# A change to a kernel

A Trainium2 kernel in Tile for eight cores. Each change is traced through the code before it is run; then its result is given, and at the end why.

## The inputs

From the reference program:

~~~python
D_MODEL = 2048
BATCH = 1
SEQ = 512
DEPTH = 1
CHUNK = 64
ATTN_WINDOW = 128
WINDOW_CHUNKS = ATTN_WINDOW // CHUNK
HEAD_DIM = 64
N_Q_HEADS = D_MODEL // (2 * HEAD_DIM)
N_KV_HEADS = 2
Q_PER_KV = N_Q_HEADS // N_KV_HEADS
ATTN_WIDTH = N_Q_HEADS * HEAD_DIM
KV_WIDTH = N_KV_HEADS * HEAD_DIM
POOL_WINDOWS = (2, 4, 8, 16)
POOL_WIDTH = D_MODEL // 2
N_POOL_GROUPS = len(POOL_WINDOWS)
POOL_GROUP = POOL_WIDTH // N_POOL_GROUPS
IN_WIDTH = ATTN_WIDTH + 2 * KV_WIDTH + POOL_WIDTH + 2 * D_MODEL
PEER_HEADS = 8
N_KEYS = 128
N_EXPERTS = N_KEYS * N_KEYS
PEER_QUERY_DIM = 256
PEER_HALF = PEER_QUERY_DIM // 2
PEER_TOPK = 16
PEER_TOKEN_BLOCK = 128
N_MOD = 6
RMS_EPS = 1e-6
kernel_name = "chunk_causal_hybrid_swa_pool_peer_block"
_drawn_inputs = setup_float32
def setup_float32(seed: int = 0) -> dict:
    key = jax.random.key(0)
    ks = jax.random.split(key, 20)
    f32 = jnp.float32
    L, D = DEPTH, D_MODEL
    def nrm(k, shape, scale):
        return jax.random.normal(k, shape, f32) * scale
    return {
        "x": nrm(ks[0], (BATCH, SEQ, D), 1.0),
        "c": nrm(ks[1], (BATCH, D), 1.0),
        "w_ada": nrm(ks[2], (L, D, N_MOD * D), 0.5 * D ** -0.5),
        "b_ada": nrm(ks[3], (L, N_MOD * D), 0.01),
        "norm1_g": 1.0 + nrm(ks[4], (L, D), 0.05),
        "w_in": nrm(ks[5], (L, D, IN_WIDTH), D ** -0.5),
        "q_norm_g": 1.0 + nrm(ks[6], (L, HEAD_DIM), 0.05),
        "k_norm_g": 1.0 + nrm(ks[7], (L, HEAD_DIM), 0.05),
        "attn_sinks": nrm(ks[8], (L, N_Q_HEADS), 1.0),
        "pool_group_w": nrm(ks[9], (L, N_POOL_GROUPS, POOL_GROUP, POOL_GROUP), POOL_GROUP ** -0.5),
        "pool_scale": 1.0 + nrm(ks[10], (L, POOL_WIDTH), 0.1),
        "w_branch_attn": nrm(ks[11], (L, ATTN_WIDTH, D), ATTN_WIDTH ** -0.5),
        "w_branch_pool": nrm(ks[12], (L, POOL_WIDTH, D), POOL_WIDTH ** -0.5),
        "w_out": nrm(ks[13], (L, D, D), D ** -0.5),
        "norm2_g": 1.0 + nrm(ks[14], (L, D), 0.05),
        "w_query": nrm(ks[15], (L, D, PEER_HEADS * PEER_QUERY_DIM), D ** -0.5),
        "sub_keys": nrm(ks[16], (L, PEER_HEADS, 2, N_KEYS, PEER_HALF), PEER_HALF ** -0.5),
        "expert_down": nrm(ks[17], (L, N_EXPERTS, D), D ** -0.5),
        "expert_up": nrm(ks[18], (L, N_EXPERTS, D), (PEER_HEADS * PEER_TOPK) ** -0.5),
    }
def setup_float32(seed=0):
    import zlib
    import numpy as np
    out = dict(_drawn_inputs(seed))
    spreads = {}
    factors = {'b_ada': 8.0,
     'norm1_g': 6.721,
     'q_norm_g': 8.0,
     'k_norm_g': 8.0,
     'attn_sinks': 8.0,
     'pool_scale': 3.853,
     'norm2_g': 8.0,
     'w_query': 3.842,
     'sub_keys': 3.865,
     'expert_down': 4.283,
     'expert_up': 3.845}
    for name, (base, spread) in spreads.items():
        noise = np.random.default_rng([zlib.crc32(name.encode()), seed]).standard_normal(out[name].shape)
        drawn = base * np.exp(spread * noise) if base else spread * noise
        out[name] = __import__('jax').numpy.asarray(drawn.astype(out[name].dtype))
    for name, factor in factors.items():
        out[name] = (out[name] * factor).astype(out[name].dtype)
    return out
def setup_inputs():
    return {k: jnp.asarray(v).astype(jnp.bfloat16) for k, v in setup_float32(0).items()}
~~~

## The kernel

This version passes the check below. Parts that the changes do not touch are left out, as marked.

~~~python
import numpy as np
from concourse import mybir
import concourse.bass as bass
AF = mybir.ActivationFunctionType
ALU = mybir.AluOpType
AX = mybir.AxisListType
bf = mybir.dt.bfloat16
f16 = mybir.dt.float16
f32 = mybir.dt.float32
u16 = mybir.dt.uint16
RG = [list(range(8))]
EPS = 1e-6
NWT = 18
NNAT = 3
def input_shard_spec():
    c8 = ("core_a", "core_b", "hbm")
    return {
        "expert_down": (None, c8, None),
        "expert_up": (None, c8, None),
        "sub_keys": (None, c8, None, None, None),
        "attn_sinks": (None, c8),
        "w_branch_attn": (None, None, c8),
        "w_branch_pool": (None, None, c8),
        "w_out": (None, None, c8),
        "w_query": (None, None, c8),
        "norm2_g": (None, c8),
    }
def core_table():
    tab = np.zeros((8, 128, 24), np.float32)
    for r in range(8):
        w = 2 ** (r // 2 + 1)
        for k in range(4):
            tab[r, :, k] = 1.0 if 2 ** k < w else 0.0
        tab[r, :, 4] = 1.0 / w
        for t in range(16):
            tab[r, :, 8 + t] = w / min(t + 1, w)
    return tab
def kernel(tc, ins, outs):
    nc = tc.nc
    V, A, G, T, S = nc.vector, nc.scalar, nc.gpsimd, nc.tensor, nc.sync
    pid = S.partition_id()
    apid = A.partition_id()
    gpid = G.partition_id()
    def pace(ins, ev):
        tc.add_manual_dep(ins.ins, ev.ins.name, mybir.DependencyInfo(mybir.DependencyClass.Sync, mybir.DependencyReason.DATA),
                          reason="pace")
    pool_ordered = [True]
    def exchange(out, inp, **pat):
        with tc.collective(replica_groups=RG, shared_outs=[out], sems=1) as cc:
            (recv,) = cc.sems
            inc = cc.remote_dma_broadcast_einops(out, inp, remote_sem=recv, **pat)
            m = G.memset(P0.tile([1, 1], f32, name="mark", tag="mark", bufs=24)[:], 0.0)
            if not pool_ordered[0]:
                tc.keep_in_program_order(m)
            cc.wait_inc(recv, inc, acquire=[out])
        return m
    def gather(out, inp, pat):
        return exchange(out, inp, repeat=pat)
    def a2a(out, inp, pat):
        return exchange(out, inp, rearrange=pat)
    ET = mybir.EngineType
    with tc.sbuf_pool(name="p0", bufs=1) as P0, tc.psum_pool(name="ps", bufs=2) as PS:
        def acc(name="acc"):
            return PS.tile([128, 512], f32, name=name, tag="acc", bufs=4)
        def tpp(dt=bf, n=1024):
            return PS.tile([128, n], dt, name="tp", tag="tp", bufs=2)
        def smp(name="smp", shape=(128, 512)):
            return PS.tile(list(shape), f32, name=name, tag="sm", bufs=2)
        def rsqrt(out, in_, scale=1.0):
            A.activation(out=out, in_=in_, func=AF.Sqrt, bias=epst[0:out.shape[0]], scale=scale)
            V.reciprocal(out, out)
        evac_n = [0]
        def evac(out, in_):
            evac_n[0] += 1
            if evac_n[0] % 2:
                V.tensor_copy(out, in_)
            else:
                A.copy(out, in_)
        def wt(name):
            return P0.tile([128, 8, 256], bf, name=name, tag="wt", bufs=NWT)
        def load(out, in_, ev=None):
            d = S.dma_start(out=out, in_=in_)
            if ev is not None:
                pace(d, ev)
        def wload(name, src, ev=None):
            ts = []
            for f in range(2):
                t = wt(name)
                load(t[:], src[:, 8 * f:8 * f + 8, :], ev)
                ts.append(t)
            return ts
        wada_src = ins["w_ada"][0].rearrange("(k p) c -> p k c", p=128)
        def ada_load(c, ev=None):
            return wload("ada", wada_src[:, :, bass.ds(pid * 256 + 2048 * c, 256)], ev)
        dsrc = ins["expert_down"][0].rearrange("(b p) d -> p b d", p=128)
        usrc = ins["expert_up"][0].rearrange("(b p) d -> p b d", p=128)
        nats, dT = [], []
        def down_load(n, ev=None):
            for _ in range(n):
                nat = P0.tile([128, 2048], bf, name="nat", tag="nat", bufs=NNAT)
                load(nat[:], dsrc[:, len(nats), :], ev)
                nats.append(nat)
        def down_block():
            nat = nats[len(dT)]
            t = P0.tile([128, 16, 128], bf, name="dT", tag="wt", bufs=NWT)
            for q in range(2):
                tp = tpp()
                for j in range(8):
                    k = 8 * q + j
                    T.transpose(tp[:, 128 * j:128 * j + 128], nat[:, 128 * k:128 * k + 128], identb[:])
                evac(t[:, 8 * q:8 * q + 8, :].rearrange("p a e -> p (a e)"), tp[:])
            dT.append(t)
        def hx(t, k):
            return t[:, :, k, :]
        identb = P0.tile([128, 128], bf, name="identb")
        identh = P0.tile([128, 128], f16, name="identh")
        ones1b = P0.tile([128, 1], bf, name="ones1b")
        iotaE = P0.tile([128, 128, 16], f16, name="iotaE")
        iota16 = P0.tile([128, 16], f16, name="iota16")
        x1T = P0.tile([128, 2, 512], f32, name="x1T")
        modv = P0.tile([128, 12], f32, name="modv")
        vecT = P0.tile([128, 64], f32, name="vecT")
        vecT2 = P0.tile([128, 32], f32, name="vecT2")
        sc2 = P0.tile([128, 16, 2], f16, name="sc2")
        dg2 = P0.tile([128, 2, 128], f16, name="dg2")
        epst = P0.tile([128, 1], f32, name="epst")
        dummy = P0.tile([1, 1], f32, name="dummy")
        skT = P0.tile([128, 2, 128], bf, name="skT")
        hT = P0.tile([128, 8, 16, 64], f16, name="hT", tag="xT_h2g", bufs=1)
        def mod_chunk(c, t, vt):
            mp = smp("modp", (128, 2, 2))
            for h in range(2):
                for k in range(16):
                    T.matmul(mp[:, h, :], lhsT=t[k // 8][:, k % 8, 128 * h:128 * h + 128], rhs=sc2[:, k, :],
                             start=(k == 0), stop=(k == 15))
            tmp = P0.tile([128, 2], f32, name="modtmp", bufs=2)
            V.tensor_tensor(out=tmp[:], in0=mp[:, :, 0], in1=vt, op=ALU.add)
            V.tensor_tensor(out=modv[:, 2 * c:2 * c + 2], in0=mp[:, :, 1], in1=tmp[:], op=ALU.add)
        with tc.sbuf_pool(name="p1", bufs=1) as P1, \
                tc.manual_schedule(engines={ET.SP, ET.PE, ET.DVE, ET.Activation, ET.Pool}):
            def t2k(name, shape=(128, 512), dt=f32):
                return P1.tile(list(shape), dt, name=name, tag="t2k", bufs=7)
            win = ins["w_in"][0].rearrange("(k p) c -> p k c", p=128)
            xs = P1.tile([64, 2048], bf, name="xs", tag="xs_gat")
            vec = P1.tile([64, 128], bf, name="vec")
            V.memset(vec[:], 0.0)
            V.memset(epst[:], EPS)
            V.memset(identb[:], 0.0)
            load(xs[:], ins["x"][0, bass.ds(pid * 64, 64), :])
            A.dma_start(out=vec[0:16, :], in_=ins["c"][0].rearrange("(a b) -> a b", b=128))
            A.dma_start(out=vec[16:32, :], in_=ins["norm1_g"][0].rearrange("(a b) -> a b", b=128))
            for c in range(2):
                A.dma_start(out=vec[36 + 2 * c:38 + 2 * c, :],
                            in_=ins["b_ada"][0, bass.ds(apid * 256 + 2048 * c, 256)].rearrange("(a b) -> a b", b=128))
            ada = [ada_load(0), ada_load(1)]
            wkv = wload("wkv", win[:, :, 1024:1280])
            G.affine_select(out=identb[:], in_=identb[:], compare_op=ALU.not_equal, fill=1.0, base=0,
# ... lines 158 to 160 left out
            onesf = P1.tile([128, 128], f32, name="onesf")
            V.memset(onesf[:], 1.0)
            vec2 = P1.tile([32, 128], bf, name="vec2")
            V.memset(vec2[:], 0.0)
            hsel = P1.tile([128, 128], f32, name="hsel")
# ... lines 166 to 168 left out
            identf = P1.tile([128, 128], f32, name="identf")
# ... lines 170 to 172 left out
            tabt = P1.tile([128, 24], f32, name="tabt")
            G.dma_start(out=tabt[:], in_=ctab[bass.ds(gpid, 1)].rearrange("a p k -> (a p) k"))
            sinkr = P1.tile([1, 2], bf, name="sinkr")
            G.dma_start(out=sinkr[:], in_=ins["attn_sinks"][:, :])
            qkg = P1.tile([2, 128], bf, name="qkg")
# ... lines 178 to 180 left out
            selT = P1.tile([128, 128], f32, name="selT")
# ... lines 182 to 184 left out
            pws = [P1.tile([128, 528], f32, name=f"pw{i}") for i in range(3)]
# ... lines 186 to 193 left out
            silu = P1.tile([128, 16], f32, name="silu")
            ssq = P1.tile([64, 1], f32, name="ssq")
            junk = t2k("junk", (64, 1024), bf)
            ssq2 = P1.tile([64, 2], f32, name="ssq2")
# ... lines 198 to 204 left out
            dgr = P1.tile([64, 64], f32, name="dgr")
# ... lines 206 to 208 left out
            rr = P1.tile([128, 64], f32, name="rr")
# ... lines 210 to 216 left out
            mg1 = P1.tile([128, 8, 4], f32, name="mg1")
# ... lines 218 to 221 left out
            gs1 = P1.tile([128, 16], f32, name="gs1")
            V.scalar_tensor_tensor(out=gs1[:].rearrange("p (r h) -> p r h", h=2), in0=mg1[:, :, 2:4], scalar=1.0,
                                   in1=vecT[:, 16:32].rearrange("p (r h) -> p r h", h=2), op0=ALU.add, op1=ALU.mult)
            hi = P1.tile([128, 16, 64], f16, name="hi", tag="hl_wbp")
# ... lines 226 to 238 left out
            hkv = P1.tile([128, 16, 2, 64], f16, name="hkv", tag="hkv_wc")
# ... lines 240 to 245 left out
            qkT = P1.tile([128, 2], f32, name="qkT")
            V.tensor_copy(qkT[:], qkp[:, 0:2])
            gqk = P1.tile([128, 1], f32, name="gqk")
            V.scalar_tensor_tensor(out=gqk[:], in0=qkT[:, 0:1], scalar=0.125, in1=qkT[:, 1:2], op0=ALU.mult, op1=ALU.mult)
            sink2 = P1.tile([1, 2], f32, name="sink2")
            V.tensor_copy(sink2[:], sinkr[:])
            sinkrow = P1.tile([1, 128], f32, name="sinkrow")
# ... lines 253 to 255 left out
            sink = P1.tile([128, 1], f32, name="sink")
# ... lines 257 to 261 left out
            zv = P1.tile([128, 128], f32, name="zv")
            zk2 = P1.tile([128, 2, 2, 64], f32, name="zk2")
# ... lines 264 to 270 left out
            kvs = P1.tile([128, 8, 96], f32, name="kvs", tag="kvs_pT")
            ksq = P1.tile([128, 2, 64], f32, name="ksq")
# ... lines 273 to 275 left out
            aq, ap_ = acc("aq"), acc("ap_")
            def mm_q(k0, k1):
                for k in range(k0, k1):
                    T.matmul(aq[:], lhsT=wqp[k // 8][:, k % 8, 0:128], rhs=hx(hT, k), start=(k == 0), stop=(k == 15))
            def mm_p(k0, k1):
                for k in range(k0, k1):
                    T.matmul(ap_[:], lhsT=wqp[k // 8][:, k % 8, 128:256], rhs=hx(hT, k), start=(k == 0), stop=(k == 15))
# ... lines 283 to 285 left out
            rk = P1.tile([128, 2, 64], f32, name="rk")
# ... lines 287 to 290 left out
            kvr = P1.tile([128, 8, 96], f32, name="kvr")
# ... lines 292 to 300 left out
            wbp = P1.tile([128, 8, 256], bf, name="wbp", tag="hl_wbp")
# ... lines 302 to 307 left out
            vw = P1.tile([128, 8, 64], f16, name="vw")
# ... lines 309 to 327 left out
            rq = P1.tile([128, 8], f32, name="rq")
# ... lines 329 to 338 left out
            mx = P1.tile([128, 8], f32, name="mx")
# ... lines 340 to 343 left out
            nmx = P1.tile([128, 8], f32, name="nmx")
            V.tensor_scalar(out=nmx[:], in0=mx[:], scalar1=sink[:], scalar2=-1.0, op0=ALU.max, op1=ALU.mult)
            A.activation(out=dummy[:], in_=epst[0:1, :], func=AF.Exp)
            pr = P1.tile([128, 8, 128], f16, name="pr")
            ls = P1.tile([128, 8], f32, name="ls")
            es = P1.tile([128, 8], f32, name="es")
# ... lines 350 to 355 left out
            cur = pws[0]
            def pool_step(k, cur):
                nxt = pws[1 + k % 2]
                st = 2 ** k
                V.scalar_tensor_tensor(out=nxt[:, 16:528], in0=cur[:, 16 - st:528 - st], scalar=tabt[:, k:k + 1],
                                       in1=cur[:, 16:528], op0=ALU.mult, op1=ALU.add)
                return nxt
            V.tensor_tensor(out=ls[:], in0=ls[:], in1=es[:], op=ALU.add)
            V.reciprocal(ls[:], ls[:])
            ags = []
            def mm_gate(i, k0, k1):
                if k0 == 0:
                    ags.append(acc("ag"))
                for k in range(k0, k1):
                    T.matmul(ags[i][:], lhsT=wg[i // 2][k // 8][:, k % 8, 128 * (i % 2):128 * (i % 2) + 128], rhs=hx(hT, k),
                             start=(k == 0), stop=(k == 15))
            mm_gate(0, 0, 16)
            ptp = tpp(f16)
            pT = P1.tile([128, 8, 128], f16, name="pT", tag="kvs_pT")
            for n in range(8):
                kw = 128 if n else 64
                V.tensor_scalar(out=pr[:, n, 0:kw], in0=pr[:, n, 0:kw], scalar1=ls[:, n:n + 1], scalar2=None, op0=ALU.mult)
                T.transpose(ptp[0:kw, 128 * n:128 * n + 128], pr[:, n, 0:kw], identh[:])
            V.tensor_copy(pT[0:64, 0, :], ptp[0:64, 0:128])
            V.tensor_copy(pT[:, 1:4, :].rearrange("p n q -> p (n q)"), ptp[:, 128:512])
            A.copy(pT[:, 4:8, :].rearrange("p n q -> p (n q)"), ptp[:, 512:1024])
            mm_gate(1, 0, 6)
            yps = acc("yps")
            for n in range(8):
                kw = 128 if n else 64
                for h in range(2):
                    T.matmul(yps[64 * h:64 * h + 64, 64 * n:64 * n + 64], lhsT=vw[0:kw, n, :],
                             rhs=pT[0:kw, n, 64 * h:64 * h + 64], start=True, stop=True, skip_group_check=True)
            yps2 = P1.tile([128, 2, 512], f16, name="yps2")
            for k in range(4):
                cur = pool_step(k, cur)
            V.tensor_tensor(out=cur[:, 16:32], in0=cur[:, 16:32], in1=tabt[:, 8:24], op=ALU.mult)
            A.copy(yps2[:, 0, :], yps[:])
            V.scalar_tensor_tensor(out=yps2[:, 1, :], in0=cur[:, 16:528], scalar=tabt[:, 4:5], in1=pws[0][:, 16:528],
                                   op0=ALU.mult, op1=ALU.subtract)
            yp2 = P1.tile([128, 8, 2, 512], f16, name="yp2")
            m_yp = gather(yp2[:], yps2[:], "R p c f -> S p R c f")
            adas[3] = ada_load(3, m_yp)
            wout = wload("wout", ins["w_out"][0].rearrange("(k p) c -> p k c", p=128), m_yp)
            adas[4] = ada_load(4, m_yp)
            skn = P1.tile([128, 2, 128], bf, name="skn")
            load(skn[:], ins["sub_keys"][0, 0].rearrange("h k d -> k h d"), m_yp)
            down_load(3, m_yp)
            G.iota(iotaE[:], pattern=[[1, 128], [0, 16]], base=0, channel_multiplier=0, allow_small_or_imprecise_dtypes=True)
            G.iota(iota16[:], pattern=[[1, 16]], base=0, channel_multiplier=0, allow_small_or_imprecise_dtypes=True)
            gat = P1.tile([128, 4, 512], f16, name="gat", tag="xs_gat")
            A.activation(out=gat[:, 0, :], in_=ags[0][:], func=AF.Sigmoid)
            mm_gate(1, 6, 16)
            A.activation(out=gat[:, 1, :], in_=ags[1][:], func=AF.Sigmoid)
            for i in (2, 3):
                mm_gate(i, 0, 16)
                A.activation(out=gat[:, i, :], in_=ags[i][:], func=AF.Sigmoid)
            vps2 = tpp()
            T.transpose(vps2[:, 0:32], vec2[:], identb[0:32, 0:32])
            V.tensor_copy(vecT2[:], vps2[:, 0:32])
            wc = P1.tile([128, 8, 256], f16, name="wc", tag="hkv_wc")
            pgTs = {}
            def wc_t(g):
                tp = tpp()
                for dh in range(2):
                    for ch in range(2):
                        T.transpose(tp[:, 256 * dh + 128 * ch:256 * dh + 128 * ch + 128],
                                    pgw[:, 2 * g + ch, 128 * dh:128 * dh + 128], identb[:])
                pgT = P1.tile([128, 2, 256], f16, name="pgT", bufs=2)
                pgTl = P1.tile([128, 2, 256], f16, name="pgTl", bufs=2)
                for dh in range(2):
                    i = 2 * g + dh
                    V.tensor_scalar(out=pgT[:, dh, :], in0=tp[:, 256 * dh:256 * dh + 256], scalar1=vecT2[:, i:i + 1],
                                    scalar2=None, op0=ALU.mult)
                    V.scalar_tensor_tensor(out=pgTl[:, dh, :], in0=tp[:, 256 * dh:256 * dh + 256],
                                           scalar=vecT2[:, i:i + 1], in1=pgT[:, dh, :], op0=ALU.mult, op1=ALU.subtract)
                pgTs[g] = (pgT, pgTl)
            def wc_m(g):
                for ch in range(2):
                    cp = smp("cp")
                    for j, w in enumerate(pgTs[g]):
                        for dh in range(2):
                            T.matmul(cp[:, 0:256], lhsT=w[:, dh, 128 * ch:128 * ch + 128], rhs=wbp[:, 2 * g + dh, :],
                                     start=(j == 0 and dh == 0), stop=(j == 1 and dh == 1))
                    A.copy(wc[:, 2 * g + ch, :], cp[:, 0:256])
            wc_t(0)
            wc_t(1)
            mod_chunk(2, adas[2], vecT2[:, 8:10])
            wc_m(0)
            wc_t(2)
# ... lines 446 to 450 left out
            for m in range(2):
                ba, bp = acc("ba"), acc("bp")
                for k in range(8):
                    T.matmul(bp[:], lhsT=wc[:, k, 128 * m:128 * m + 128], rhs=yp2[:, k, 1, :], start=(k == 0), stop=(k == 7))
# ... lines 455 to 457 left out
                t2 = t2k("mt2")
                V.tensor_tensor(out=t2[:], in0=bp[:], in1=gat[:, 2 + m, :], op=ALU.mult)
                V.tensor_tensor(out=t1[:], in0=ba[:], in1=gat[:, m, :], op=ALU.mult)
                V.tensor_tensor(out=mgs[:, m, :], in0=t1[:], in1=t2[:], op=ALU.add)
            mgg = P1.tile([128, 8, 2, 512], f16, name="mgg")
            m_mgg = gather(mgg[:], mgs[:], "R p a f -> S p R a f")
            down_load(1, m_mgg)
            wqry = wload("wqry", ins["w_query"][0].rearrange("(k p) c -> p k c", p=128), m_mgg)
            down_load(2, m_mgg)
            xlT = P1.tile([128, 2, 512], bf, name="xlT")
            tp = tpp()
            for h in range(2):
                for b in range(4):
                    T.transpose(tp[:, 512 * h + 128 * b:512 * h + 128 * b + 128],
                                xl[:, b, 128 * h:128 * h + 128], identb[:])
            A.copy(xlT[:].rearrange("p a t -> p (a t)"), tp[:])
            mod_chunk(3, adas[3], vecT2[:, 10:12])
            mod_chunk(4, adas[4], vecT2[:, 12:14])
            gs2 = P1.tile([128, 2], f32, name="gs2")
            V.scalar_tensor_tensor(out=gs2[:], in0=modv[:, 8:10], scalar=1.0, in1=vecT2[:, 16:18], op0=ALU.add, op1=ALU.mult)
            tp = tpp()
            for h in range(2):
                T.transpose(tp[:, 128 * h:128 * h + 128], skn[:, h, :], identb[:])
            V.tensor_copy(skT[:].rearrange("p h k -> p (h k)"), tp[:, 0:256])
            for i in range(3):
                down_block()
            sq2 = t2k("sq2", (128, 2, 512), bf)
            ss2 = smp("ss2", (128, 2, 4))
            aos = [acc("ao"), acc("ao")]
            A.activation(out=dummy[:], in_=epst[0:1, :], func=AF.Sqrt)
            for o in range(2):
                for k in range(16):
                    T.matmul(aos[o][:], lhsT=wout[k // 8][:, k % 8, 128 * o:128 * o + 128], rhs=mgg[:, k // 2, k % 2, :],
                             start=(k == 0), stop=(k == 15))
            for o in range(2):
                V.scalar_tensor_tensor(out=x1T[:, o, :], in0=aos[o][:], scalar=modv[:, 4 + o:5 + o], in1=xlT[:, o, :],
                                       op0=ALU.mult, op1=ALU.add)
                A.activation(out=sq2[:, o, :], in_=x1T[:, o, :], func=AF.Square)
                for b in range(4):
                    T.matmul(ss2[:, o, b:b + 1], lhsT=sq2[:, o, 128 * b:128 * b + 128], rhs=ones1b[:], start=True, stop=True,
                             skip_group_check=True)
            ssl = P1.tile([128, 4], f32, name="ssl")
            V.reduce_sum(ssl[:], ss2[:].rearrange("p o b -> p b o"), axis=AX.X)
            ssg = P1.tile([128, 8, 4], f32, name="ssg")
            m_ss = gather(ssg[:], ssl[:], "R p f -> S p R f")
            down_load(3, m_ss)
            down_block()
            sst = P1.tile([128, 4], f32, name="sst")
            V.reduce_sum(sst[:], ssg[:].rearrange("p r b -> p b r"), axis=AX.X)
            rsqrt(sst[:], sst[:], 1.0 / 2048)
            dgr2 = t2k("dgr2", (128, 4, 128))
            r2 = smp("r2")
            for b in range(4):
                V.tensor_scalar(out=dgr2[:, b, :], in0=identf[:], scalar1=sst[:, b:b + 1], scalar2=None, op0=ALU.mult)
                T.matmul(r2[:, 128 * b:128 * b + 128], lhsT=onesf[:], rhs=dgr2[:, b, :], start=True, stop=True)
            h2s = t2k("h2s", (128, 2, 512), f16)
            for o in range(2):
                hu = t2k("hu")
                V.scalar_tensor_tensor(out=hu[:], in0=x1T[:, o, :], scalar=gs2[:, o:o + 1], in1=r2[:], op0=ALU.mult, op1=ALU.mult)
                A.activation(out=h2s[:, o, :], in_=hu[:], func=AF.Identity, bias=modv[:, 6 + o:7 + o])
            h2g = P0.tile([128, 8, 2, 512], f16, name="h2g", tag="xT_h2g", bufs=1)
            m_h2 = gather(h2g[:], h2s[:], "R p a f -> S p R a f")
            down_load(16 - len(nats), m_h2)
            for i in range(5):
                down_block()
        pool_ordered[0] = False
        SPM = tc.manual_schedule(engines={ET.SP})
        SPM.__enter__()
        with tc.high_priority(offset=-200000):
            while len(dT) < 16:
                down_block()
            mod_chunk(5, ada_load(5), vecT2[:, 14:16])
            for h in range(2):
                V.tensor_scalar(out=dg2[:, h, :], in0=identb[:], scalar1=modv[:, 10 + h:11 + h], scalar2=None, op0=ALU.mult)
        with tc.sbuf_pool(name="p2", bufs=1) as P2:
            x1hi = P2.tile([128, 2, 512], f16, name="x1hi")
            x1lo = P2.tile([128, 2, 512], f16, name="x1lo")
            G.tensor_copy(x1hi[:], x1T[:])
            G.tensor_tensor(out=x1lo[:], in0=x1T[:], in1=x1hi[:], op=ALU.subtract)
            pqh = P2.tile([128, 2, 512], f16, name="pqh")
            pql = P2.tile([128, 2, 512], f16, name="pql")
            for h in range(2):
                aq2 = acc("aq2")
                for k in range(16):
                    T.matmul(aq2[:], lhsT=wqry[k // 8][:, k % 8, 128 * h:128 * h + 128], rhs=h2g[:, k // 2, k % 2, :],
                             start=(k == 0), stop=(k == 15))
                A.copy(pqh[:, h, :], aq2[:])
                V.tensor_tensor(out=pql[:, h, :], in0=aq2[:], in1=pqh[:, h, :], op=ALU.subtract)
            ssb = P2.tile([128, 4, 2, 128], f32, name="ssb")
            for bb in range(2):
                sp2 = smp("sp2", (128, 4, 128))
                for j in range(4):
                    b, h = 2 * bb + j // 2, j % 2
                    T.matmul(sp2[:, j, :], lhsT=pqh[:, h, 128 * b:128 * b + 128], rhs=skT[:, h, :], start=True, stop=False)
                    T.matmul(sp2[:, j, :], lhsT=pql[:, h, 128 * b:128 * b + 128], rhs=skT[:, h, :], start=False, stop=True)
                A.copy(ssb[:, 2 * bb:2 * bb + 2, :, :].rearrange("p b h k -> p (b h k)"), sp2[:].rearrange("p a k -> p (a k)"))
            sv = P2.tile([128, 4, 2, 16], f32, name="sv")
            si = P2.tile([128, 4, 2, 16], u16, name="si")
            top = P2.tile([128, 4, 16], f32, name="top")
            pos = P2.tile([128, 4, 16], u16, name="pos")
            def top16(vals, out_v, out_i, n):
                tmp = P2.tile([128, n], f32, name=f"tk{n}", bufs=2)
                V.max(out_v[:, 0:8], vals)
                V.match_replace(out=tmp[:], in_to_replace=out_v[:, 0:8], in_values=vals, imm_value=-3.0e38)
                V.max(out_v[:, 8:16], tmp[:])
                V.max_index(out_i[:, 0:8], out_v[:, 0:8], vals)
                V.max_index(out_i[:, 8:16], out_v[:, 8:16], tmp[:])
            for b in range(4):
                for h in range(2):
                    top16(ssb[:, b, h, :], sv[:, b, h, :], si[:, b, h, :], 128)
                cand = P2.tile([128, 16, 16], f32, name="cand", bufs=2)
# ... lines 569 to 571 left out
            gt = P2.tile([128, 4, 16], f32, name="gt")
            V.tensor_tensor(out=gt[:], in0=top[:], in1=top[:, :, 0:1].to_broadcast([128, 4, 16]), op=ALU.subtract)
            A.activation(out=gt[:], in_=gt[:], func=AF.Exp)
            gsum = P2.tile([128, 4], f32, name="gsum")
            V.reduce_sum(gsum[:], gt[:], axis=AX.X)
            V.reciprocal(gsum[:], gsum[:])
            pk = P2.tile([128, 4, 3, 16], f16, name="pk")
            V.tensor_tensor(out=pk[:, :, 2, :], in0=gt[:], in1=gsum[:].unsqueeze(2).to_broadcast([128, 4, 16]), op=ALU.mult)
            sif = P2.tile([128, 4, 2, 16], f16, name="sif")
            V.tensor_copy(sif[:], si[:])
            pab = P2.tile([128, 2, 64], u16, name="pab")
            pabf = P2.tile([128, 2, 64], f16, name="pabf")
            posf = pos[:].rearrange("p b k -> p (b k)")
            V.tensor_scalar(out=pab[:, 0, :], in0=posf, scalar1=4, scalar2=None, op0=ALU.logical_shift_right)
            V.tensor_scalar(out=pab[:, 1, :], in0=posf, scalar1=15, scalar2=None, op0=ALU.bitwise_and)
            V.tensor_copy(pabf[:], pab[:])
            for ab, eng in ((0, V), (1, G)):
                oh = P2.tile([128, 64, 16], f16, name=f"oh{ab}")
                V.tensor_tensor(out=oh[:], in0=pabf[:, ab, :].unsqueeze(2).to_broadcast([128, 64, 16]),
                                  in1=iota16[:].unsqueeze(1).to_broadcast([128, 64, 16]), op=ALU.is_equal)
                for b in range(4):
                    eng.tensor_tensor(out=oh[:, 16 * b:16 * b + 16, :], in0=oh[:, 16 * b:16 * b + 16, :],
                                      in1=sif[:, b, ab, :].unsqueeze(1).to_broadcast([128, 16, 16]), op=ALU.mult)
                ohr = P2.tile([128, 64], f32, name=f"ohr{ab}")
                V.reduce_sum(ohr[:], oh[:], axis=AX.X)
                V.tensor_copy(pk[:, :, ab, :], ohr[:].rearrange("p (b k) -> p b k", b=4))
            pks = P2.tile([64, 4, 2, 48], f16, name="pks")
            for u in range(2):
                V.tensor_copy(pks[:, :, u, :], pk[64 * u:64 * u + 64, :, :, :].rearrange("p b c k -> p b (c k)"))
            pkr = P2.tile([64, 8, 48], f16, name="pkr")
            a2a(pkr[:], pks[:].rearrange("p b u f -> p (b u) f"), "R p S f -> S p R f")
            pkc = P2.tile([64, 3, 8, 16], f16, name="pkc")
            V.tensor_copy(pkc[:], pkr[:].rearrange("p r (c k) -> p c r k", c=3))
            ijp = tpp(f16)
            for c in range(3):
                T.transpose(ijp[:, 64 * c:64 * c + 64], pkc[:, c, :, :].rearrange("p r k -> p (r k)"), identh[0:64, 0:64])
            ijg = P2.tile([128, 3, 64], f16, name="ijg")
            V.tensor_copy(ijg[:].rearrange("p c t -> p (c t)"), ijp[:, 0:192])
            gsend = P2.tile([128, 8, 16, 64], f16, name="gsend", tag="gs16")
            gv = gsend[:].rearrange("p s i t -> p (s i) t")
            for bt in range(4):
                oi = P2.tile([128, 128, 16], f16, name="oi", tag="oi", bufs=2)
                oj = P2.tile([128, 128, 16], f16, name="oj", tag="oj", bufs=2)
                idx = [ijg[:, c, 16 * bt:16 * bt + 16].unsqueeze(1).to_broadcast([128, 128, 16]) for c in range(3)]
                V.tensor_tensor(out=oj[:], in0=iotaE[:], in1=idx[1], op=ALU.is_equal)
                V.tensor_tensor(out=oi[:], in0=iotaE[:], in1=idx[0], op=ALU.is_equal)
                V.tensor_tensor(out=oj[:], in0=oj[:], in1=idx[2], op=ALU.mult)
                for q in range(4):
                    gp = smp("gp", (128, 4, 128))
                    for t in range(4):
                        T.matmul(gp[:, t, :], lhsT=oj[:, :, 4 * q + t], rhs=oi[:, :, 4 * q + t], start=True, stop=True)
                    t0 = 16 * bt + 4 * q
                    A.copy(gv[:, :, t0:t0 + 4].rearrange("p i t -> p t i"), gp[:])
            grecv = P2.tile([128, 8, 16, 64], f16, name="grecv", tag="gr16")
            a2a(grecv[:].rearrange("p r i t -> p r (i t)"), gsend[:].rearrange("p s i t -> p s (i t)"), "R p S f -> S p R f")
            act = P2.tile([128, 16, 512], bf, name="act")
            ups = []
            for i in range(16):
                aa = acc("aa")
                for k in range(16):
                    T.matmul(aa[:], lhsT=dT[i][:, k, :], rhs=h2g[:, k // 2, k % 2, :], start=(k == 0), stop=(k == 15))
                A.activation(out=act[:, i, :], in_=aa[:], func=AF.Gelu)
                u = P0.tile([128, 2048], bf, name="up", tag="wt", bufs=NWT)
                S.dma_start(out=u[:], in_=usrc[:, i, :])
                ups.append(u)
            for i in range(16):
                av = act[:, i, :].rearrange("p (r a) -> p r a", r=8)
                V.tensor_tensor(out=av, in0=av, in1=grecv[:, :, i, :], op=ALU.mult)
            pieces = ((0, 256), (256, 128), (384, 64), (448, 64))
            state = []
            def up_send(pc, hook):
                t0, W = pieces[pc]
                ysend = P2.tile([128, 8, 2, W], bf, name=f"ysend{pc}", tag="gs16" if pc == 0 else "oi", bufs=1 if pc == 0 else 2)
                yrecv = P2.tile([128, 8, 2, W], bf, name=f"yrecv{pc}", tag="gr16" if pc == 0 else "oj", bufs=1 if pc == 0 else 2)
                for s in range(8):
                    yp = acc("yp")
                    for h in range(2):
                        d0 = 256 * s + 128 * h
                        for i in range(16):
                            T.matmul(yp[:, W * h:W * h + W], lhsT=ups[i][:, d0:d0 + 128], rhs=act[:, i, t0:t0 + W],
                                     start=(i == 0), stop=(i == 15))
                    evac(ysend[:, s, :, :].rearrange("p h t -> p (h t)"), yp[:, 0:2 * W])
                    if s == 5 and hook:
                        hook()
                a2a(yrecv[:].rearrange("p r h t -> p r (h t)"), ysend[:].rearrange("p s h t -> p s (h t)"), "R p S f -> S p R f")
                state.append(yrecv)
            def finish_piece(pc):
                t0, W = pieces[pc]
                yrecv = state[pc]
                nb, pw = max(W // 128, 1), min(W, 128)
                osend = P2.tile([pw, nb, 256], bf, name=f"osend{pc}")
                for b in range(nb):
                    tt = t0 + 128 * b
                    fp = smp("fp")
                    for h in range(2):
                        o = fp[0:pw, 128 * h:128 * h + 128]
                        T.matmul(o, lhsT=x1hi[:, h, tt:tt + pw], rhs=identh[:], start=True, stop=False)
                        T.matmul(o, lhsT=x1lo[:, h, tt:tt + pw], rhs=identh[:], start=False, stop=False)
                        for r in range(8):
                            T.matmul(o, lhsT=yrecv[:, r, h, 128 * b:128 * b + pw], rhs=dg2[:, h, :], start=False, stop=(r == 7))
                    evac(osend[:, b, :], fp[0:pw, 0:256])
                for b in range(nb):
                    og = P0.tile([pw, 8, 256], bf, name="og", tag="nat", bufs=NNAT)
                    gather(og[:], osend[:, b, :], "R p c -> S p R c")
                    S.dma_start(out=outs[0][0, t0 + 128 * b:t0 + 128 * b + pw, :], in_=og[:].rearrange("p r c -> p (r c)"))
            with tc.manual_schedule(engines={ET.SP, ET.PE}):
                for pc in range(4):
                    up_send(pc, (lambda: finish_piece(pc - 1)) if pc else None)
                finish_piece(3)
        SPM.__exit__(None, None, None)
~~~

## The check

Each version is built for the chip and then run in the instruction-level simulator with its race detector on. The run must end, and the outputs must be finite and agree with the reference within bounds. A version can fail by a data race, a semaphore race, a deadlock, NaN or inf, wrong values, a read of memory that it has not written, or a refusal by the build. The simulator fills memory that was never written with NaN and refuses most reads of bytes that still belong to an earlier tile. Tile gives a tile its slot at its first write; tiles of one tag take their slots in the order in which the code first writes them, while other ready work may be reordered; a deadlock over slots is found when the kernel is built. The race detector takes semaphore waits and drains, with what follows from them, as order. Queue order serves between TensorE's matmuls and transposes, except in the row-tile case below; on another engine it does not order a compute instruction's write after an earlier compute instruction's read, whatever the distance. It also counts as data races, when nothing orders them, two engines on one PSUM bank and 32-partition quadrant, reads included; two matmuls from different row tiles of one tiling mode into one bank and quadrant; and two Pool instructions in which different Q7 cores both read or both write the same 16 partitions, the cores being counted from each operand's start partition. A wait on an engine's compute instruction covers its earlier compute instructions. Most reads of SBUF or PSUM bytes last written under another tensor's name are refused, padding included.

## Change 1, to the kernel above

~~~diff
--- before.py
+++ after.py
@@ -11,7 +11,7 @@
 RG = [list(range(8))]
 EPS = 1e-6
 NWT = 18
-NNAT = 3
+NNAT = 4
 def input_shard_spec():
     c8 = ("core_a", "core_b", "hbm")
     return {
@@ -44,14 +44,11 @@
     def pace(ins, ev):
         tc.add_manual_dep(ins.ins, ev.ins.name, mybir.DependencyInfo(mybir.DependencyClass.Sync, mybir.DependencyReason.DATA),
                           reason="pace")
-    pool_ordered = [True]
     def exchange(out, inp, **pat):
         with tc.collective(replica_groups=RG, shared_outs=[out], sems=1) as cc:
             (recv,) = cc.sems
             inc = cc.remote_dma_broadcast_einops(out, inp, remote_sem=recv, **pat)
             m = G.memset(P0.tile([1, 1], f32, name="mark", tag="mark", bufs=24)[:], 0.0)
-            if not pool_ordered[0]:
-                tc.keep_in_program_order(m)
             cc.wait_inc(recv, inc, acquire=[out])
         return m
     def gather(out, inp, pat):
@@ -70,9 +67,9 @@
             A.activation(out=out, in_=in_, func=AF.Sqrt, bias=epst[0:out.shape[0]], scale=scale)
             V.reciprocal(out, out)
         evac_n = [0]
-        def evac(out, in_):
+        def evac(out, in_, act_only=False):
             evac_n[0] += 1
-            if evac_n[0] % 2:
+            if evac_n[0] % 2 and not act_only:
                 V.tensor_copy(out, in_)
             else:
                 A.copy(out, in_)
@@ -100,7 +97,7 @@
                 nat = P0.tile([128, 2048], bf, name="nat", tag="nat", bufs=NNAT)
                 load(nat[:], dsrc[:, len(nats), :], ev)
                 nats.append(nat)
-        def down_block():
+        def down_block(act_only=False):
             nat = nats[len(dT)]
             t = P0.tile([128, 16, 128], bf, name="dT", tag="wt", bufs=NWT)
             for q in range(2):
@@ -108,7 +105,7 @@
                 for j in range(8):
                     k = 8 * q + j
                     T.transpose(tp[:, 128 * j:128 * j + 128], nat[:, 128 * k:128 * k + 128], identb[:])
-                evac(t[:, 8 * q:8 * q + 8, :].rearrange("p a e -> p (a e)"), tp[:])
+                evac(t[:, 8 * q:8 * q + 8, :].rearrange("p a e -> p (a e)"), tp[:], act_only)
             dT.append(t)
         def hx(t, k):
             return t[:, :, k, :]
@@ -400,7 +397,7 @@
             adas[4] = ada_load(4, m_yp)
             skn = P1.tile([128, 2, 128], bf, name="skn")
             load(skn[:], ins["sub_keys"][0, 0].rearrange("h k d -> k h d"), m_yp)
-            down_load(3, m_yp)
+            down_load(4, m_yp)
             G.iota(iotaE[:], pattern=[[1, 128], [0, 16]], base=0, channel_multiplier=0, allow_small_or_imprecise_dtypes=True)
             G.iota(iota16[:], pattern=[[1, 16]], base=0, channel_multiplier=0, allow_small_or_imprecise_dtypes=True)
             gat = P1.tile([128, 4, 512], f16, name="gat", tag="xs_gat")
@@ -461,9 +458,8 @@
                 V.tensor_tensor(out=mgs[:, m, :], in0=t1[:], in1=t2[:], op=ALU.add)
             mgg = P1.tile([128, 8, 2, 512], f16, name="mgg")
             m_mgg = gather(mgg[:], mgs[:], "R p a f -> S p R a f")
-            down_load(1, m_mgg)
             wqry = wload("wqry", ins["w_query"][0].rearrange("(k p) c -> p k c", p=128), m_mgg)
-            down_load(2, m_mgg)
+            down_load(4, m_mgg)
             xlT = P1.tile([128, 2, 512], bf, name="xlT")
             tp = tpp()
             for h in range(2):
@@ -500,7 +496,7 @@
             V.reduce_sum(ssl[:], ss2[:].rearrange("p o b -> p b o"), axis=AX.X)
             ssg = P1.tile([128, 8, 4], f32, name="ssg")
             m_ss = gather(ssg[:], ssl[:], "R p f -> S p R f")
-            down_load(3, m_ss)
+            down_load(1, m_ss)
             down_block()
             sst = P1.tile([128, 4], f32, name="sst")
             V.reduce_sum(sst[:], ssg[:].rearrange("p r b -> p b r"), axis=AX.X)
@@ -518,18 +514,10 @@
             h2g = P0.tile([128, 8, 2, 512], f16, name="h2g", tag="xT_h2g", bufs=1)
             m_h2 = gather(h2g[:], h2s[:], "R p a f -> S p R a f")
             down_load(16 - len(nats), m_h2)
-            for i in range(5):
+            for i in range(4):
                 down_block()
-        pool_ordered[0] = False
-        SPM = tc.manual_schedule(engines={ET.SP})
-        SPM.__enter__()
-        with tc.high_priority(offset=-200000):
-            while len(dT) < 16:
-                down_block()
-            mod_chunk(5, ada_load(5), vecT2[:, 14:16])
-            for h in range(2):
-                V.tensor_scalar(out=dg2[:, h, :], in0=identb[:], scalar1=modv[:, 10 + h:11 + h], scalar2=None, op0=ALU.mult)
-        with tc.sbuf_pool(name="p2", bufs=1) as P2:
+        with tc.sbuf_pool(name="p2", bufs=1) as P2, \
+                tc.manual_schedule(engines={ET.SP, ET.PE, ET.DVE, ET.Activation, ET.Pool}):
             x1hi = P2.tile([128, 2, 512], f16, name="x1hi")
             x1lo = P2.tile([128, 2, 512], f16, name="x1lo")
             G.tensor_copy(x1hi[:], x1T[:])
@@ -551,12 +539,29 @@
                     T.matmul(sp2[:, j, :], lhsT=pqh[:, h, 128 * b:128 * b + 128], rhs=skT[:, h, :], start=True, stop=False)
                     T.matmul(sp2[:, j, :], lhsT=pql[:, h, 128 * b:128 * b + 128], rhs=skT[:, h, :], start=False, stop=True)
                 A.copy(ssb[:, 2 * bb:2 * bb + 2, :, :].rearrange("p b h k -> p (b h k)"), sp2[:].rearrange("p a k -> p (a k)"))
+            act = P2.tile([128, 16, 512], bf, name="act")
+            ups = []
+            def expert_in(n):
+                for _ in range(n):
+                    i = len(ups)
+                    if i + 1 < 16 and len(dT) < i + 2:
+                        down_block(True)
+                    aa = acc("aa")
+                    for k in range(16):
+                        T.matmul(aa[:], lhsT=dT[i][:, k, :], rhs=h2g[:, k // 2, k % 2, :], start=(k == 0), stop=(k == 15))
+                    A.activation(out=act[:, i, :], in_=aa[:], func=AF.Gelu)
+                    if i == 2:
+                        adas[5] = ada_load(5)
+                    u = P0.tile([128, 2048], bf, name="up", tag="wt", bufs=NWT)
+                    load(u[:], usrc[:, i, :])
+                    ups.append(u)
+            expert_in(4)
             sv = P2.tile([128, 4, 2, 16], f32, name="sv")
             si = P2.tile([128, 4, 2, 16], u16, name="si")
             top = P2.tile([128, 4, 16], f32, name="top")
             pos = P2.tile([128, 4, 16], u16, name="pos")
             def top16(vals, out_v, out_i, n):
-                tmp = P2.tile([128, n], f32, name=f"tk{n}", bufs=2)
+                tmp = P2.tile([128, n], f32, name=f"tk{n}")
                 V.max(out_v[:, 0:8], vals)
                 V.match_replace(out=tmp[:], in_to_replace=out_v[:, 0:8], in_values=vals, imm_value=-3.0e38)
                 V.max(out_v[:, 8:16], tmp[:])
@@ -595,6 +600,7 @@
                 ohr = P2.tile([128, 64], f32, name=f"ohr{ab}")
                 V.reduce_sum(ohr[:], oh[:], axis=AX.X)
                 V.tensor_copy(pk[:, :, ab, :], ohr[:].rearrange("p (b k) -> p b k", b=4))
+            expert_in(2)
             pks = P2.tile([64, 4, 2, 48], f16, name="pks")
             for u in range(2):
                 V.tensor_copy(pks[:, :, u, :], pk[64 * u:64 * u + 64, :, :, :].rearrange("p b c k -> p b (c k)"))
@@ -607,6 +613,7 @@
                 T.transpose(ijp[:, 64 * c:64 * c + 64], pkc[:, c, :, :].rearrange("p r k -> p (r k)"), identh[0:64, 0:64])
             ijg = P2.tile([128, 3, 64], f16, name="ijg")
             V.tensor_copy(ijg[:].rearrange("p c t -> p (c t)"), ijp[:, 0:192])
+            expert_in(1)
             gsend = P2.tile([128, 8, 16, 64], f16, name="gsend", tag="gs16")
             gv = gsend[:].rearrange("p s i t -> p (s i) t")
             for bt in range(4):
@@ -622,21 +629,20 @@
                         T.matmul(gp[:, t, :], lhsT=oj[:, :, 4 * q + t], rhs=oi[:, :, 4 * q + t], start=True, stop=True)
                     t0 = 16 * bt + 4 * q
                     A.copy(gv[:, :, t0:t0 + 4].rearrange("p i t -> p t i"), gp[:])
+                expert_in(1)
             grecv = P2.tile([128, 8, 16, 64], f16, name="grecv", tag="gr16")
             a2a(grecv[:].rearrange("p r i t -> p r (i t)"), gsend[:].rearrange("p s i t -> p s (i t)"), "R p S f -> S p R f")
-            act = P2.tile([128, 16, 512], bf, name="act")
-            ups = []
-            for i in range(16):
-                aa = acc("aa")
-                for k in range(16):
-                    T.matmul(aa[:], lhsT=dT[i][:, k, :], rhs=h2g[:, k // 2, k % 2, :], start=(k == 0), stop=(k == 15))
-                A.activation(out=act[:, i, :], in_=aa[:], func=AF.Gelu)
-                u = P0.tile([128, 2048], bf, name="up", tag="wt", bufs=NWT)
-                S.dma_start(out=u[:], in_=usrc[:, i, :])
-                ups.append(u)
-            for i in range(16):
-                av = act[:, i, :].rearrange("p (r a) -> p r a", r=8)
-                V.tensor_tensor(out=av, in0=av, in1=grecv[:, :, i, :], op=ALU.mult)
+            def apply_gates(i0, i1):
+                for i in range(i0, i1):
+                    av = act[:, i, :].rearrange("p (r a) -> p r a", r=8)
+                    V.tensor_tensor(out=av, in0=av, in1=grecv[:, :, i, :], op=ALU.mult)
+            mod_chunk(5, adas[5], vecT2[:, 14:16])
+            for h in range(2):
+                V.tensor_scalar(out=dg2[:, h, :], in0=identb[:], scalar1=modv[:, 10 + h:11 + h], scalar2=None, op0=ALU.mult)
+            apply_gates(0, 11)
+            for i in range(11, 16):
+                expert_in(1)
+                apply_gates(i, i + 1)
             pieces = ((0, 256), (256, 128), (384, 64), (448, 64))
             state = []
             def up_send(pc, hook):
@@ -674,8 +680,6 @@
                     og = P0.tile([pw, 8, 256], bf, name="og", tag="nat", bufs=NNAT)
                     gather(og[:], osend[:, b, :], "R p c -> S p R c")
                     S.dma_start(out=outs[0][0, t0 + 128 * b:t0 + 128 * b + pw, :], in_=og[:].rearrange("p r c -> p (r c)"))
-            with tc.manual_schedule(engines={ET.SP, ET.PE}):
-                for pc in range(4):
-                    up_send(pc, (lambda: finish_piece(pc - 1)) if pc else None)
-                finish_piece(3)
-        SPM.__exit__(None, None, None)
+            for pc in range(4):
+                up_send(pc, (lambda: finish_piece(pc - 1)) if pc else None)
+            finish_piece(3)
~~~

### Trace

1. Hunks in order.
 - `NNAT = 4`: one more 4096-byte slot for tag "nat".
 - `pool_ordered` and `keep_in_program_order` are removed.
 - `evac` and `down_block` gain `act_only`, which sends both evacuations to ScalarE.
 - `down_load` counts go from 3, 1+2, 3, rest to 4, 4, 1, rest. `wqry` now loads ahead of its batch of nats.
 - The last loop of the first phase makes 4 blocks, not 5. The high-priority block (the remaining `dT`, `ada_load(5)`, `dg2`) is removed.
 - The second phase is manual on all five engines.
 - `expert_in` interleaves down blocks, expert matmuls, `ada_load(5)` and `up` loads; it touches tags "wt", "acc", "tp".
 - `tk` goes from 2 buffers to 1.
 - `mod_chunk(5, ...)` and the `dg2` writes move after the gate exchange, where the gate multiplies, now `apply_gates`, already stood.
 - The inner manual schedule goes away.

2. Space is near the limit, so it is added in bytes.
 - Outer pool: wt 18*4096 = 73728; nat 4*4096 = 16384; hT/h2g 16384; iotaE 4096; x1T 4096; marks 24*32 = 768; the small tiles about 2240. Sum about 117696.
 - p2: x1hi, x1lo, pqh, pql 8192; ssb 4096; act 16384; gs16 and gr16 32768; oi and oj 16384; oh 4096; cand 2048; osend 2560; tk 512 + 1024 if the omitted call uses n=256; the rest about 5792. Sum about 93856.
 - Total about 211552, against about 208 KiB, the usable size the Trainium skill's SBUF page gives. It fits by about 1.4 KiB. Lines 569 to 571 are not printed and could add to it. The larger nat pool beside p1 is not summed here.

3. Is Pool order lost with `keep_in_program_order`? The second phase now opens `tc.manual_schedule(engines={ET.SP, ET.PE, ET.DVE, ET.Activation, ET.Pool})`. Pool is in the set, so `m` keeps its place. Closed.

4. New operands. `A.copy` from a PSUM `tp` to SBUF bf16 is legal for ScalarE. `adas[5] = ada_load(5)` follows the form of `adas[3] =`; the definition of `adas` is left out. `mod_chunk(5, ...)` writes `modv[:, 10:12]` before both `dg2` writes read it. `act[:, i, :]` is written by Gelu before `apply_gates` reads it: `apply_gates(0, 11)` follows expert 10, and each later gate follows its own expert. Single-buffered `tk` is reused only after the last `max_index` on the same manual VectorE stream, with Tile supplying the wait. Closed.

5. nat slots in the first phase. nats 0-3 load first. nats 4-7 need the transposes of blocks 0-3. Blocks 0-2 stand before the `aos` matmuls, and block 3 stands after the `m_ss` gather. Does nat7 block SP in a circle? Block 3 is placed before `V.reduce_sum(sst...)` and needs no data from that gather; its nat is already present. The `wqry` loads come earlier on SP. No circle. nat8 needs block 4, and nats 9, 10, 11 need blocks 5, 6, 7, all of which are in the loop `for i in range(4)`. `dT` therefore has 8 entries at the end of the phase.

6. The remaining nats. `down_load(16 - len(nats), m_h2)` has `len(nats)` = 9, so it issues nats 9-15. nat12 needs nat8 released, which takes the transposes of block 8. nat13 needs block 9, nat14 block 10, nat15 block 11. All seven loads stand on SP before any second-phase load, and SP is manual in both phases. So `load(u[:], usrc[:, 0, :])` cannot issue before nat15 has its slot.

7. When do blocks 8 to 11 run? `if i + 1 < 16 and len(dT) < i + 2`: for i=0 the test is 8 < 2, false; for i=6, 8 < 8, false; for i=7, 8 < 9, true. So block 8 is at i=7 (end of bt=0), block 9 at i=8, block 10 at i=9, block 11 at i=10. The last block, 15, is at i=14.

8. First-write order in tag "wt", as the code writes it: wqry (2), dT0-7, up0, up1, ada5 (2), up2, up3, up4, up5, up6, dT8, up7, dT9, up8, and so on. Tiles of one tag are first written in code order, so dT8's first write follows those of up0 through up6.

9. Does that close a circle? Run block 8.
 - Its first eight `T.transpose` write one "tp" slot and the next eight write the other. `ijp` has been copied to `ijg`, so both slots can be free. The transposes do not write dT8. They can finish and release nat8, so nat12 can load. No circle so far.
 - The evacuation `evac(t[:, 8 * q:8 * q + 8, :]..., tp[:], act_only)` is dT8's first write. By step 8 it waits for up0. up0 stands on SP behind nat13, nat14 and nat15.
 - nat13 needs nat9 released by block 9's transposes. These need a "tp" slot, and with `bufs=2` both still hold block 8's results until the evacuation.
 - So: dT8 evacuation ← up0 ← nat13 on SP ← block 9 transposes ← tp slots ← dT8 evacuation. The circle closes.
 - ScalarE and PE being manual as well, nothing can be moved around it.

10. Could free slots rescue it? The count alone is harmless. At i=7 the live wt tiles would be few, since dT0-6 and wqry are finished and the ups have no slot yet. What holds dT8 is the order of first writes within the tag, not a lack of space. If that order did not bind, dT8 to dT11 would take free slots, nat13-15 would load, and SP would reach up0 after block 11.

11. The code before the change lacks the circle. All sixteen `dT` were written in code before `ada_load(5)` and every `up`, so no dT waited for `ada_load(5)` or an `up`.

12. Remaining places. "acc" has four slots, and each `aa` is freed by its Gelu. At the end, `og` takes nat slots after all blocks are done. `up_send` and `finish_piece` are in the same order as before. No earlier fault is seen there.

13. Weighing. The fit in step 2 is tight but holds on the printed lines. The circle of step 9 follows from SP order, the two tp slots and the order of first writes in tag "wt", and it does not depend on timing. The forecast is a deadlock over slots, found when the kernel is built. The main doubt is how strictly the order within a tag binds under a full manual schedule.

Verdict before the run: it deadlocks (chance of passing: 27 in 100).

### Result

The version passed the check.

## Why change 1 passed

A near version was refused by the build:

~~~text
ValueError: Not enough space for pool "p2" with 93.15625 kb per partition, max_allocated=0 in MemoryType.SB. There was 92.90625 kb per partition left
Pool allocated at kernel.py:580
~~~

From that version to this one:

~~~diff
--- before.py
+++ after.py
@@ -562,5 +562,5 @@
             pos = P2.tile([128, 4, 16], u16, name="pos")
             def top16(vals, out_v, out_i, n):
-                tmp = P2.tile([128, n], f32, name=f"tk{n}", bufs=2)
+                tmp = P2.tile([128, n], f32, name=f"tk{n}")
                 V.max(out_v[:, 0:8], vals)
                 V.match_replace(out=tmp[:], in_to_replace=out_v[:, 0:8], in_values=vals, imm_value=-3.0e38)
~~~

Space is the narrowest point, and one line keeps it: `tmp = P2.tile([128, n], f32, name=f"tk{n}")`. The near version has `bufs=2` there and is refused: the message gives pool "p2" 93.15625 kb with 92.90625 kb left, so it is 256 bytes short. One buffer saves 512 bytes for `tk128`, which is enough alone. With a 1024-byte `tk256` (its call is not printed), p2 falls from 95392 to 93856 bytes, under the 95136 left, with 1280 to spare. The rule comes from the message: a pool must fit in what the outer pool leaves. `NNAT = 4` takes 4096 of those bytes.

The single buffer stays safe: the next `V.match_replace` that writes `tmp` follows `V.max_index(out_i[:, 8:16], out_v[:, 8:16], tmp[:])` on manual VectorE, and Tile supplies the waits for reuse.

The forecast circle over `dT`, `up` and `nat` did not form. Slot count is no obstacle: at expert 10, ten `up`, two `dT` and two `ada` tiles make 14 of `NWT = 18`. Which link of the circle is absent, the tag order between dT8 and `up0` or the SP order behind nat13, no run shows.

On a chip. No chip run of this version is shown, and a pass in the simulator leaves that open.

The trace in hindsight. Step 9 went wrong. It closed a circle through "By step 8 it waits for up0" and "up0 stands on SP behind nat13, nat14 and nat15". The first is the check's own rule: tiles of one tag are first written in the order in which the code writes them, so step 8's list stands. The second comes from step 6, which carried SP order across two separate `tc.manual_schedule` regions and concluded that `up0` "cannot issue before nat15 has its slot"; nothing printed states that. With the rest of the circle as traced, the pass points to step 6 as the false link; this is inferred, since no run isolates it. Step 10 was right that slots are not short, but its way out depends on the tag order not binding, so its count of live tiles does not decide the question.

Step 13 was false with step 9. Step 2 was right to call the fit tight: its p2 sum, 93856, equals the message's figure less 1536. With its outer sum of 117696, the 95136 left put the limit at 212832, not at 208 KiB = 212992, so the margin is 1280, not 1440.

To carry over. When a change adds a buffer to an outer pool, add up the inner pool in bytes and see whether a removed second buffer pays for it. Before forecasting a slot deadlock, test each link between engines separately, above all an engine order carried from one manual region into the next.
